# A change to a kernel

A Trainium2 kernel in raw Bass. Each change is traced through the code before it is run; then its result is given, and at the end why.

## The inputs

From the reference program:

~~~python
D_MODEL = 1024
BATCH = 1
SEQ = 1024
DEPTH = 2
N_MIXERS = 2
N_GDN_LAYERS = (DEPTH + N_MIXERS - 1) // N_MIXERS
N_GLA_LAYERS = DEPTH // N_MIXERS
CHUNK = 64
CONV_K = 4
GDN_HEADS = 8
GDN_DK = 128
GDN_DV = 256
GDN_KEY = GDN_HEADS * GDN_DK
GDN_VAL = GDN_HEADS * GDN_DV
GDN_QKV = 2 * GDN_KEY + GDN_VAL
GDN_IN = GDN_QKV + GDN_VAL + 2 * GDN_HEADS
GLA_HEADS = 4
GLA_DK = 128
GLA_DV = 256
GLA_KEY = GLA_HEADS * GLA_DK
GLA_VAL = GLA_HEADS * GLA_DV
GLA_RANK = 16
GLA_GATE_NORM = 16.0
GLA_IN = 2 * GLA_KEY + 2 * GLA_VAL + GLA_RANK
DEEP_ALPHA = (2.0 * DEPTH) ** 0.25
DEEP_BETA = (8.0 * DEPTH) ** -0.25
LN_EPS = 1e-5
RMS_EPS = 1e-6
L2_EPS = 1e-6
DEPTH_2 = 1
N_META = 16
BLOCK = 128
PAD = BLOCK - N_META
WINDOW = 128
A_HEADS = 8
A_KV_HEADS = 2
A_HEAD_DIM = 64
B_HEADS = 8
B_HEAD_DIM = 64
B_Q_RANK = 256
B_KV_RANK = 128
IDX_HEADS = 4
IDX_DIM = 64
TOPK_MAX = 256
N_BUCKETS = 32
MAX_DISTANCE = 128
TOTAL_HEADS = A_HEADS + B_HEADS
EPS = 1e-6
NEG = -1e30
def setup_inputs(seed=0):
    out = dict(first_inputs(seed))
    for name, value in second_inputs(seed + 1).items():
        if name != "x":
            out[name + "_2"] = value
    return out
def setup_inputs(seed=0):
    import zlib
    import numpy as np
    out = dict(_drawn_inputs(seed))
    spreads = {}
    factors = {'gdn_norm_w': 8.0,
     'gla_b_gk': 4.798,
     'gla_norm_w': 8.0,
     'attn_norm_g_2': 3.48,
     'b_gates_2': 8.0,
     'q_norm_g_2': 8.0,
     'kv_norm_g_2': 7.266,
     'idx_k_ln_g_2': 6.475,
     'idx_k_ln_b_2': 8.0,
     'sinks_2': 64.0,
     'rel_bias_2': 2.988,
     'ffn_norm_g_2': 6.584}
    for name, (base, spread) in spreads.items():
        noise = np.random.default_rng([zlib.crc32(name.encode()), seed]).standard_normal(out[name].shape)
        drawn = base * np.exp(spread * noise) if base else spread * noise
        out[name] = jnp.asarray(drawn.astype(out[name].dtype))
    for name, factor in factors.items():
        out[name] = (out[name] * factor).astype(out[name].dtype)
    return out
~~~

## The kernel

This version passes the check below. Parts that the changes do not touch are left out, as marked.

~~~python
import math
from contextlib import ExitStack
import numpy as np
import concourse.bass as bass
from concourse import mybir
F32 = mybir.dt.float32
BF16 = mybir.dt.bfloat16
I32 = mybir.dt.int32
ALU = mybir.AluOpType
ACT = mybir.ActivationFunctionType
AX = mybir.AxisListType
T = 1024
D = 1024
NT = T // 128
NMETA = 16
NKEY = NMETA + T
ALPHA = (2.0 * 2) ** 0.25
NEG = -1e30
FILL = -3.0e38
MARK = -3.3e38
# ... lines 21 to 38 left out
class Queue:
    def __init__(self, sem):
        self.sem, self.ops, self.n, self.seen, self.pending = sem, [], 0, {}, []
    def do(self, fn, after=(), inc=True):
        need = {}
        todo = [*self.pending, after]
        self.pending = []
        while todo:
            t = todo.pop()
            if t is None:
                continue
            if isinstance(t, list) or (isinstance(t, tuple) and not (len(t) == 2 and isinstance(t[1], int))):
                todo += list(t)
                continue
            need[t[0]] = max(need.get(t[0], 0), t[1])
        waits = [(s, v) for s, v in need.items() if self.seen.get(s, 0) < v]
        for s, v in waits:
            self.seen[s] = v
        self.n += bool(inc)
        self.ops.append((waits, fn, inc))
        return (self.sem, self.n)
# ... lines 60 to 64 left out
def program(nc, I, out, stop_after=None):
    ctx = ExitStack()
    with ctx:
# ... lines 68 to 74 left out
        PE, AC, DV, PL, SP = (Queue(sem(f"s_{n}")) for n in ("pe", "act", "dve", "pool", "sp"))
        engines = [PE, AC, DV, PL]
        def mm(o, l, r, start, stop, after=(), inc=False):
            return PE.do(lambda e: e.matmul(o, l, r, start=start, stop=stop), after, inc)
        def tr(o, i, ident, after=(), inc=False):
            return PE.do(lambda e: e.transpose(o, i, ident), after, inc)
        def act(o, i, f, after=(), bias=0.0, scale=1.0, acc=None):
            if acc is None:
                return AC.do(lambda e: e.activation(o, i, f, bias=bias, scale=scale), after)
            return AC.do(lambda e: e.activation(o, i, f, bias=bias, scale=scale, accum_out=acc), after)
        def ts(o, i, s1, s2, o0, o1=None, after=(), q=None):
            if o1 is None:
                return (q or DV).do(lambda e: e.tensor_scalar(o, i, s1, None, o0), after)
            return (q or DV).do(lambda e: e.tensor_scalar(o, i, s1, s2, o0, o1), after)
        def stt(o, i0, s, i1, o0, o1, after=()):
            return DV.do(lambda e: e.scalar_tensor_tensor(o, i0, s, i1, o0, o1), after)
        def tt(o, i0, i1, op, after=(), q=None):
            return (q or DV).do(lambda e: e.tensor_tensor(o, i0, i1, op), after)
        def cp(o, i, after=()):
            return DV.do(lambda e: e.tensor_copy(o, i), after)
        def red(o, i, op, after=()):
            return DV.do(lambda e: e.tensor_reduce(o, i, AX.X, op), after)
        def recip(o, i, after=()):
            return DV.do(lambda e: e.reciprocal(o, i), after)
        def mset(o, v, after=(), q=None):
            return (q or PL).do(lambda e: e.memset(o, v), after)
        def asel(o, i, pattern, base, mult, op, fill, after=()):
# ... lines 102 to 104 left out
        def dma(o, i, key, after=(), q=None):
            if key not in dma_sems:
                dma_sems[key] = [sem(f"d_{key}"), 0]
            s = dma_sems[key]
            prev = (s[0], s[1]) if s[1] else None
            s[1] += 16
            k = s[0]
            (q or SP).do(lambda e: e.dma_start(o, i).then_inc(sem_names[k], 16), [after, prev], inc=False)
            return (s[0], s[1])
        def marks():
            return [q.last() for q in engines]
# ... lines 116 to 122 left out
        xT = sb("xT", [128, 8, T])
        consts = sb("consts", [128, 5 * 128])
        ident, U, ones, U16 = (consts[:, i * 128:(i + 1) * 128] for i in range(4))
        cm05 = consts[:, 512:640]
# ... lines 127 to 129 left out
        def take(n):
            a = top[0]
            top[0] += n
            assert top[0] <= AR, top[0]
            return arena[:, a:a + n]
        PP = [ctx.enter_context(nc.psum_tensor(f"pp{i}", [128, 1024], F32))[:, :] for i in range(4)]
        bank = [PP[i // 2][:, (i % 2) * 512:(i % 2) * 512 + 512] for i in range(8)]
        freed = [None] * 8
        class Banks:
            def __init__(self, ids, pair=False):
                self.ids, self.at, self.pair = ids, 0, pair
            def get(self):
                i = self.ids[self.at % len(self.ids)]
                self.at += 1
                both = [2 * i, 2 * i + 1] if self.pair else [i]
                w = []
                for b in both:
                    assert freed[b] != "held", b
                    w.append(freed[b])
                    freed[b] = "held"
                return (PP[i] if self.pair else bank[i]), w, both
        def give(both, t):
            for b in both:
                freed[b] = t
# ... lines 154 to 172 left out
        def drop(s, t):
            load_next(s, t)
# ... lines 175 to 178 left out
        def sm(n):
            a = cursor[0]
            cursor[0] += n
            assert cursor[0] <= 832, cursor[0]
            return small[:, a:a + n]
# ... lines 184 to 190 left out
        tcm = mset(cm05, -0.5)
# ... lines 192 to 197 left out
        def rsqrt(o, i, after=()):
            n = i.shape[-1]
            return tt(o, i, cm05[0:i.shape[0], 0:n], ALU.pow, [after, tcm], q=PL)
        def interleave(gens):
            live = list(gens)
            while live:
                for g in list(live):
                    for _ in range(g[1]):
                        try:
                            next(g[0])
                        except StopIteration:
                            live.remove(g)
                            break
# ... lines 211 to 213 left out
        st = {}
# ... lines 215 to 250 left out
        def gated_norm(o, t_o, rq, gs, t_gs, scr, scr_free, tiny, key):
            ss, ms, r, f = tiny
# ... lines 253 to 262 left out
            for j in range(2):
                c = slice(j * 256, (j + 1) * 256)
                t2 = stt(gs[:, c], o[:, c], f[:, j:j + 1], gs[:, c], ALU.mult, ALU.mult, [t, t_gs, t_o])
            st[key] = t2
            return t2, tss
        def layer_norm_tile(n, g_row, b_row, t_rows, tiny):
            stats, mv, r = tiny[n % 2]
            v = y[:, n, :]
            ta = [DV.do(lambda e, c=c: e.bn_stats(stats[:, c * 6:c * 6 + 6], v[:, c * 512:c * 512 + 512]),
# ... lines 272 to 277 left out
            t_n, t_y = [], []
# ... lines 279 to 292 left out
        def rms_rows(src, dst, p, t_src, dst_free, tn, n_feat, eps=1e-6):
            ss, ms, r = tn
            t = act(dst, src, ACT.Square, [t_src, dst_free], acc=ss[0:p, :])
            t = ts(ms[0:p, :], ss[0:p, :], 1.0 / n_feat, eps, ALU.mult, ALU.add, t, q=PL)
            t = rsqrt(r[0:p, :], ms[0:p, :], t)
            return act(dst, src, ACT.Copy, [t], scale=r[0:p, 0:1])
        def to_xT(n, src, t_src, ring, free, gcol=None):
# ... lines 300 to 326 left out
        S = take(512)
# ... lines 328 to 401 left out
        def feature_tile(w, c, width, pairs, after):
            got = []
            run(feature_steps(w, c, width, pairs, after, got))
            return got
# ... lines 406 to 409 left out
        group_end = None
        for g in range(4):
            wqk, t_wqk, s_qk = slab("gdn_qk", g)
            wv, t_wv, s_v = slab("gdn_v", g)
            pairs = Banks([0, 1], pair=True)
# ... lines 415 to 422 left out
            def finish_v(i, a, acc, t_s):
# ... lines 424 to 426 left out
                hd = 2 * g + i // 2
# ... lines 428 to 445 left out
            def convolve(i, w_, t_w, c):
# ... lines 447 to 456 left out
                acc = accs[a]
# ... lines 458 to 489 left out
            t2 = tt(pj(s_kbe), pj(s_A), two(eg), ALU.mult, t)
            t3 = tt(pj(s_kd), two(ekd), rk, ALU.mult, t2)
# ... lines 492 to 499 left out
            def t_phase(n):
                p = n % 2
                cs = slice(n * 128, (n + 1) * 128)
# ... lines 503 to 522 left out
                for j in range(2):
                    c = slice(j * 128, (j + 1) * 128)
                    t_kd.append(act(kd[p][:, c], b[:, c], ACT.Copy, [tp1, prev2, t_all, rr, t_kbe],
                                    scale=pj(s_kd)[:, n, j:j + 1]))
# ... lines 527 to 555 left out
                tA = [act(A[:, j * 128:(j + 1) * 128], b[:, j * 128:(j + 1) * 128], ACT.Copy, [tp, t_sc, prev, tA0],
                          scale=pj(s_A)[:, n, j:j + 1]) for j in range(2)]
# ... lines 558 to 576 left out
                for l in range(1, 7):
# ... lines 578 to 594 left out
                    lo = 0 if l < 6 else 256
# ... lines 596 to 605 left out
            def recur(n, fin):
                p = n % 2
                cs = slice(n * 128, (n + 1) * 128)
                ready = rec[("T", n)]
                X = XX[p]
                rb = rec["banks"]
# ... lines 612 to 623 left out
                if n:
# ... lines 625 to 629 left out
                    t_o1 = [act(o1s[:, j * 256:(j + 1) * 256], b[:, j * 256:(j + 1) * 256], ACT.Copy,
                                [tp, rec.get("o1_read"), group_end],
                                scale=v3(eg)[:, n, h0 + j:h0 + j + 1]) for j in range(2)]
# ... lines 633 to 708 left out
        def finish(t_out):
# ... lines 710 to 719 left out
            def _(e):
# ... lines 721 to 724 left out
            def _(e):
                play(PE, e)
            @block.vector
            def _(e):
                play(DV, e)
            @block.scalar
            def _(e):
                play(AC, e)
            @block.gpsimd
            def _(e):
                play(PL, e)
        def dump():
            o3 = out.rearrange("(n p) d -> p n d", p=128)
            return [dma(o3, y[:, :, :], "out", [st["y"], barrier()])]
# ... lines 739 to 749 left out
        qe, kd, AT, eb = ([take(256), take(256)] for _ in range(4))
        ob, S, oT = (take(512) for _ in range(3))
# ... lines 752 to 754 left out
        t_mi = dma(mi, I["imasks"], "mi", group_end)
        wlow = wba[:, :]
        t_wlow = dma(wlow, I["w_low"], "w_ba", group_end)
        wup = rows[0:17, 0:512]
        t_wup = [dma(rows[0:16, 0:512], I["w_up"], "wup", group_end), dma(rows[16:17, 0:512], I["b_gk"], "bgk", group_end)]
        ss_, ms_, r_, f_ = (sm(2) for _ in range(4))
        nwg = sm(2)
        t_nwg = ts(nwg, nwg, 0.5, None, ALU.mult, None, dma(nwg, I["gla_nw"], "gla_nw", group_end))
        gcol = sm(8)
        t_g = dma(gcol, I["attn_g"], "attn_g", group_end)
        tiny = [(sm(1), sm(1), sm(1)) for _ in range(2)]
        hn_free = [None, None]
        low_b, low_w, low_h = Banks([2], pair=True).get()
        t_one = mset(lowT[0:32, :], 1.0, group_end)
        def low_rank(hf):
            for k in range(8):
                tp = mm(low_b[0:16, hf * 512:hf * 512 + 512], wlow[:, k * 16:(k + 1) * 16], xT[:, k, hf * 512:hf * 512 + 512],
                        k == 0, k == 7, [low_w, t_wlow, st["xT"][hf * 4:hf * 4 + 4]], k == 7)
            return tp
        t_z = [mset(AT[0], 0.0, group_end), mset(AT[1], 0.0, group_end)]
        for g in range(2):
            wqk, t_wqk, s_qk = slab("gla_qk", g)
            wv, t_wv, s_v = slab("gla_v", g)
            pairs = Banks([0, 1], pair=True)
            ring = Banks([6, 7])
            t_gk, t_qk = [], []
            def put_qk(i, b, tp, h):
                t_qk.append(act(qk[:, i, :], b, ACT.Copy, [tp, group_end], scale=128.0 ** -0.5 if i < 2 else 1.0))
                give(h, t_qk[-1])
            if g == 0:
                low_rank(0)
                for i, got in enumerate(feature_pair(wqk, 0, 128, 512, pairs, t_wqk, rest_of_gdn)):
                    put_qk(i, *got)
                tp = low_rank(1)
                t_low = act(lowT[0:16, :], low_b[0:16, :], ACT.Copy, [tp, t_one])
                give(low_h, t_low)
            for n in range(8):
                b, w, h = ring.get()
# ... lines 793 to 801 left out
            t_gk = stt(g2, g2, 0.0, x2, ALU.min, ALU.subtract, t)
            for i in range(len(t_qk), 4):
                got = feature_tile(wqk, i * 128, 512, pairs, t_wqk)
                put_qk(i, *got)
            drop(s_qk, got[1])
            ring = Banks([4, 5])
            t_vs = []
            def values_steps():
                for n in range(8):
                    b, w, h = ring.get()
                    for k in range(8):
                        tp = mm(b, xT[:, k, n * 128:(n + 1) * 128], wv[:, k * 512:(k + 1) * 512], k == 0, k == 7,
                                [w, t_wv, st["xT"][n]], k == 7)
# ... lines 815 to 818 left out
                if g == 0:
                    drop(s_v, tp)
# ... lines 821 to 825 left out
            fill_ring = Banks([0, 1])
            tb = Banks([2, 3, 4, 5])
            rec = {"banks": Banks([6, 7])}
            hn = [slots[s_v][:, 2048:3072], slots[s_v][:, 3072:4096]]
            def t_phase(n):
                p = n % 2
                cs = slice(n * 128, (n + 1) * 128)
# ... lines 833 to 839 left out
                t_b = act(bb, b[:, 0:256], ACT.Copy, [tp, prev])
# ... lines 841 to 843 left out
                t = [ts(kdf[:, j * 128:(j + 1) * 128], bb[:, j * 128:(j + 1) * 128], bb[:, j * 128 + 127:j * 128 + 128],
                        None, ALU.subtract, None, [t_b, prev]) for j in range(2)]
                t_ek = act(kdf, kdf, ACT.Exp, t, scale=-1.0)
                e3 = kdf.rearrange("p (j c) -> p j c", j=2)
                t_qe = tt(qe[p].rearrange("p (j c) -> p j c", j=2), qk[:, 0:2, cs],
                          eb[p].rearrange("p (j c) -> p j c", j=2), ALU.mult, [t_eb, t_qk, prev2])
                t_kf = tt(kdf.rearrange("p (j c) -> p j c", j=2), qk[:, 2:4, cs], e3, ALU.mult, [t_ek, t_qk, prev])
                yield
                b, w, h = tb.get()
                for j in range(2):
                    tp = tr(b[:, j * 128:(j + 1) * 128], kdf[:, j * 128:(j + 1) * 128], ident, [w, t_kf], j == 1)
                t_kd = act(kd[p], b[:, 0:256], ACT.Copy, [tp, prev2])
# ... lines 856 to 858 left out
                for j in range(2):
                    tp = mm(b[:, j * 128:(j + 1) * 128], qk[:, 2 + j, cs], qk[:, j, cs], True, True, [w, t_qk], j == 1)
                A3 = AT[p].rearrange("p (j c) -> p j c", j=2)
                def pick(l, b, h, tp, t_at):
                    m = mi[:, l, :].unsqueeze(1).to_broadcast([128, 2, 128])
                    d = b[:, 0:256].rearrange("p (j c) -> p j c", j=2)
                    t = DV.do(lambda e: e.copy_predicated(A3, m, d), [tp, t_at, t_mi, prev2, t_z])
# ... lines 866 to 870 left out
                def prepare(l):
                    m_ = 1 << l
                    x_ = 128 // m_
# ... lines 874 to 876 left out
                    ref = bv[:, :, 0, m_ - 1:m_].to_broadcast([128, x_, m_])
                    t_e = [tt(Fv[:, :, 0, :], ref, bv[:, :, 0, :], ALU.subtract, [t_b, t_F[l % 2]]),
                           tt(Fv[:, :, 1, :], bv[:, :, 1, :], ref, ALU.subtract, [t_b, t_F[l % 2]])]
                    t_e = act(F_, F_, ACT.Exp, t_e)
                    t_f = []
                    for half, lo in ((0, 2), (1, 0)):
                        for j in range(2):
                            src = qk[:, lo + j, cs].rearrange("p (x t m) -> p x t m", t=2, m=m_)[:, :, half, :]
                            xs = slice(j * (x_ // 2), (j + 1) * (x_ // 2))
                            t_f.append(tt(Fv[:, xs, half, :], src, Fv[:, xs, half, :], ALU.mult, [t_e, t_qk]))
# ... lines 887 to 902 left out
            def recur(n, fin):
                p = n % 2
                ready = rec[("T", n)]
                rb = rec["banks"]
                t_S = rec.get("S")
                b, w, h = rb.get()
# ... lines 909 to 921 left out
                if n < 7:
                    b, w, h = rb.get()
# ... lines 924 to 927 left out
                    if n:
                        t_s = [stt(S[:, j * 256:(j + 1) * 256], S[:, j * 256:(j + 1) * 256],
                                   eb[p][:, j * 128 + 127:j * 128 + 128], b[:, j * 256:(j + 1) * 256], ALU.mult, ALU.add,
# ... lines 931 to 944 left out
            def norm(n, ring):
                yield from layer_norm_tile(n, *st["rows"], st["t_rows"], ln_tiny)
                for _ in range(3):
                    yield
                d = n % 2
                t = rms_rows(y[:, n, :], hn[d], 128, st["y"][n], [hn_free[d], st["t_v"]], tiny[d], 1024)
                for _ in range(5):
                    yield
                hn_free[d] = to_xT(n, hn[d], t, ring, [st[("gate_mm", n)], t_g], gcol)
            def fill(n):
                if n >= 1:
                    yield from emit_out(n - 1)
                if n + 1 < 8:
                    yield from gate(n + 1)
            def first():
                yield from gate(0)
                yield from recur(0, fin)
            tb = Banks([6, 7])
            interleave([(t_phase(0), 1), (values_steps(), 1)])
            tb = Banks([2, 3, 4] if g == 1 else [2, 3, 4, 5])
            for n in range(8):
                gens = [(recur(n, fin) if n else first(), 1), (fill(n), 1)]
                if n + 1 < 8:
                    gens.insert(0, (t_phase(n + 1), 1))
                if g == 1 and n >= 2:
                    gens.append((norm(n - 2, Banks([5])), 1))
                interleave(gens)
                if n == 6:
                    drop(s_g, st[("gate_mm", 7)])
            run(emit_out(7))
            drop(s_o, fin[-1])
            group_end = marks()
        def rest_of_gla(s_v=s_v):
            interleave([(norm(6, Banks([6])), 1), (norm(7, Banks([7])), 1)])
            drop(s_v, [hn_free, st["y"][7]])
        if stop_after == "gla":
            rest_of_gla()
            finish(dump())
            return
        top[0] = cursor[0] = 0
        scratch_dram = nc.dram_tensor("gates_scratch", (NT, 128, 2048), F32, kind="Internal").ap()
        skew_t = nc.dram_tensor("skew_scratch", (16, 128, 384), F32, kind="Internal")
        skew = skew_t.ap()
        ckvT, akT = take(NKEY), take(NKEY)
        ckv = take(1152).rearrange("p (n c) -> p n c", n=9)
        av = take(1152).rearrange("p (n c) -> p n c", n=9)
        aqT = take(4096).rearrange("p (t c) -> p t c", t=4)
        bqnT = take(2048).rearrange("p (t c) -> p t c", t=2)
        few = take(672)
        free_at = top[0]
        mT = take(128)
# ... lines 996 to 1009 stand in the diff
        t_ikg = [dma(ikg, I["idx_g"].partition_broadcast(128), "ikg", group_end),
                 dma(ikb, I["idx_b"].partition_broadcast(128), "ikb", group_end)]
        t_sink = dma(sink, I["sinks"].partition_broadcast(128), "sink", group_end)
        t_meta = dma(hnb[0][0:16, :], I["meta"], "meta", group_end)
        t_one = mset(relb[0:64, :], 1.0, group_end)
        t_rel = dma(relb[0:32, :], I["rel_bias"], "relb", [group_end, t_one])
        t_oh = [dma(onehot[a], I["onehot"][a], f"oh{a}", group_end) for a in range(2)]
        wf, t_wf, s_work = slab("b_feat", 0)
        pairs = Banks([1, 2], pair=True)
# ... lines 1019 to 1084 stand in the diff
        for src, blocks in ((few, range(0, 4)), (space[:, 2 * NKEY:4096], range(4, 8))):
            at_ = 0
            for i in blocks:
                n = (144 + 128 * i) // 2
                vis.append(src[:, at_:at_ + n].bitcast(BF16))
                at_ += n
        def chunks(n):
            return [(a, min(512, n - a)) for a in range(0, n, 512)]
        at = {}
        idx_b = Banks([3, 6, 7])
        def index_scores(i):
# ... lines 1096 to 1108 stand in the diff
                        t = ts(wk[:, a:a + c], b[:, 0:c], 0.0, s, ALU.max, ALU.mult, [tp, free])
                    else:
                        t2 = act(b[:, 0:c], b[:, 0:c], ACT.Relu, tp)
                        t = stt(wk[:, a:a + c], b[:, 0:c], s, wk[:, a:a + c], ALU.mult, ALU.add, [t2, t])
                    give(h, t)
                    yield
                t_w.append(t)
            diag = wk[:, N - 128:N]
            at[("scores", i)] = asel(diag, diag, [[-1, 128]], 0, 1, ALU.is_ge, FILL, t_w)
        def top_keys(i):
            wk, v = work[i % 2], vis[i]
            N = 144 + 128 * i
            t = at[("scores", i)]
            for r_ in range(TOPK // 8):
                t = DV.do(lambda e: e.max(m8, wk[:, 0:N]), t)
# ... lines 1124 to 1135 stand in the diff
            for i in range(1, 8):
                ahead = index_scores(i + 1) if i < 7 else iter(())
                for cost in top_keys(i):
                    next(ahead, None)
                    yield cost + 0.3
                for _ in ahead:
                    yield 0.5
# ... lines 1143 to 1191 stand in the diff
                    yield 2.6
                b, tp, h = got
# ... lines 1194 to 1200 stand in the diff
                ws, t_ws, s_ws = slab("b_gates", g)
                t_row = dma(rows_b, I["b_gates"][512 * g:512 * g + 512].partition_broadcast(128), "bg",
                            [group_end, gate_row_read])
                for n in range(8):
                    b, w, h = ring.get()
                    for k in range(8):
                        tp = mm(b, xT[:, k, n * 128:(n + 1) * 128], ws[:, k * 512:(k + 1) * 512], k == 0, k == 7,
                                [w, t_ws, st["xT"][n]], k == 7)
                    yield 6.9
                    sg = stage[n_st % 4]
                    t = tt(sg, b, rows_b, ALU.add, [tp, t_row, stage_free[n_st % 4]])
                    gate_row_read = t
                    give(h, t)
                    t = act(sg, sg, ACT.Tanh, t, scale=0.5)
                    t = dma(scratch_dram[n, :, g * 512:(g + 1) * 512], sg, f"gst{n_st % 4}", t)
                    stage_free[n_st % 4] = t
                    t_gate_st.append(t)
                    n_st += 1
                if g < 2:
                    drop(s_ws, tp)
                else:
                    held_slots.append(s_ws)
        def weave(gens):
            clock = [0.0] * len(gens)
            while gens:
                i = min(range(len(gens)), key=lambda j: clock[j])
                try:
                    clock[i] += next(gens[i])
                except StopIteration:
                    del gens[i], clock[i]
        weave([projections(), indices()])
        group_end = barrier()
        top[0] = free_at
        spaces = [[work[0], 0, NKEY], [work[1], 0, NKEY], [arena[:, top[0]:AR], 0, AR - top[0]]]
        spaces += [[slots[s][:, :], 0, 4096] for s in held_slots[1:]]
        def room(n):
            for sp in spaces:
                if sp[1] + n <= sp[2]:
                    sp[1] += n
                    return sp[0][:, sp[1] - n:sp[1]]
            raise AssertionError(n)
        Sb = [room(NKEY) for _ in range(3)]
        TA = room(2048).rearrange("p (j q k) -> p j q k", j=4, q=2)
        TB = room(2048).rearrange("p (h k) -> p h k", h=8)
        PT = [room(1152).rearrange("p (t q) -> p t q", t=9) for _ in range(2)]
        wuq = room(1024)
        wuk = room(512).rearrange("p (t c) -> p t c", t=4)
        wuv = room(512)
# ... lines 1249 to 1251 left out
        sS = [room(512).rearrange("p (q k) -> p q k", q=2) for _ in range(2)]
        PA = [room(512) for _ in range(2)]
        oaT = xT[:, 0:4, :]
        obT = xT[:, 4:8, :]
# ... lines 1256 to 1258 left out
        t_TA = dma(TA.rearrange("p j q k -> p (j q) k"), skewed(0), "TA", [group_end, t_skew])
        t_TB = dma(TB, skewed(1), "TB", [group_end, t_skew])
        t_wu = [dma(wuq, I["w_uq"], "wuq", group_end), dma(wuk.rearrange("p t c -> p (t c)"), I["w_uk"], "wuk", group_end),
                dma(wuv, I["w_uv"], "wuv", group_end)]
        swa_t = [tuple(sm(2) for _ in range(6)) for _ in range(2)]
        mla_t = [tuple(sm(1) for _ in range(3)) for _ in range(3)]
        swa_s, mla_s, mla_p, small_b = Banks([0], pair=True), Banks([3, 4]), Banks([5, 6]), Banks([7, 2])
# ... lines 1266 to 1268 left out
        def swa_scores(m):
            i, j, d, cs, k0, ln, bo = swa_keys(m)
# ... lines 1271 to 1273 left out
            for p in range(2):
                r = slice(64 * p, 64 * p + 64)
                tp = mm(b[:, p * 512:p * 512 + ln], aqT[r, j, cs], akT[r, k0:k0 + ln], True, True, w, p == 1)
            t = stt(s_[:, :, 0:ln], b.rearrange("p (q k) -> p q k", q=2)[:, :, 0:ln], 0.125, TA[:, j, :, bo:bo + ln],
                    ALU.mult, ALU.add, [tp, t_TA, at.get(("sS", d))])
            give(h, t)
            t = red(mx, s_[:, :, 0:ln], ALU.max, t)
            t = tt(mx, mx, sink[:, 2 * j:2 * j + 2], ALU.max, [t, t_sink])
            t = ts(nm, mx, -1.0, None, ALU.mult, None, t)
            te = tt(es, sink[:, 2 * j:2 * j + 2], mx, ALU.subtract, [t, at.get(("sS", d))])
            at[("x", m)] = [act(s_[:, p, 0:ln], s_[:, p, 0:ln], ACT.Exp, t, bias=nm[:, p:p + 1], acc=sm_[:, p:p + 1])
                            for p in range(2)] + [act(es, es, ACT.Exp, te)]
        def swa_scale(m):
            i, j, d, cs, k0, ln, bo = swa_keys(m)
            mx, nm, sm_, es, dn, rd = swa_t[d]
            t = tt(dn, sm_, es, ALU.add, at[("x", m)])
            t = recip(rd, dn, t)
            at[("p", m)] = [ts(sS[d][:, p, 0:ln], sS[d][:, p, 0:ln], rd[:, p:p + 1], None, ALU.mult, None, t, q=PL)
                            for p in range(2)]
        def swa_turn(m):
            i, j, d, cs, k0, ln, bo = swa_keys(m)
# ... lines 1295 to 1297 left out
            for p in range(2):
                tr(b[0:first, p * 256:p * 256 + 128], s_[:, p, 0:first], ident, [w, at[("p", m)]])
                tp = tr(b[:, p * 256 + 128:p * 256 + 256], s_[:, p, first:first + 128], ident, [], p == 1)
# ... lines 1301 to 1303 left out
            if i:
                t = [act(PA[d], b, ACT.Copy, [tp, at.get(("PA", d))])]
            else:
                t = [act(pa[0:16, :, 0, :], bb_[0:16, :, 0, :], ACT.Copy, [tp, at.get(("PA", d))]),
                     act(pa[:, :, 1, :], bb_[:, :, 1, :], ACT.Copy, [tp, at.get(("PA", d))])]
            give(h, t)
            at[("t", m)] = t
        def swa_values(m):
            i, j, d, cs, k0, ln, bo = swa_keys(m)
# ... lines 1313 to 1315 left out
            for p in range(2):
                r = slice(64 * p, 64 * p + 64)
                mm(b[r, 0:128], av[0:first, i, r], pa[0:first, p, 0, :], True, False, [w, at[("t", m)]])
                tp = mm(b[r, 0:128], av[:, i + 1, r], pa[:, p, 1, :], False, True, [], p == 1)
            at[("PA", d)] = tp
            give(h, act(oaT[:, j, cs], b[:, 0:128], ACT.Copy, tp))
        def queries(i):
            cs = slice(i * 128, (i + 1) * 128)
            b, w, h = small_b.get()
            for t_ in range(4):
                for kt in range(2):
                    tp = mm(b[:, t_ * 128:(t_ + 1) * 128], wuq[:, kt * 512 + t_ * 128:kt * 512 + t_ * 128 + 128],
                            bqnT[:, kt, cs], kt == 0, kt == 1, [w, t_wu], t_ == 3 and kt == 1)
            at[("q", i)] = act(qTb.rearrange("p t c -> p (t c)"), b, ACT.Copy, [tp, at.get("qTb")])
            give(h, at[("q", i)])
        def absorbed(i):
            t_q = []
            for odd in range(2):
                b, w, h = small_b.get()
                r = slice(64 * odd, 64 * odd + 64)
                for hh in range(4):
                    tp = mm(b[:, hh * 128:(hh + 1) * 128], wuk[r, hh, :], qTb[r, hh, :], True, True,
                            [w, at[("q", i)]], hh == 3)
                t_q.append(act(qab[i % 2][:, odd:8:2, :], b.rearrange("p (h c) -> p h c", h=4), ACT.Copy,
# ... lines 1340 to 1343 left out
        def keys(k):
            i = k // 8
            tiles = [(0, 0, 16)] + [(t_, 16 + 128 * (t_ - 1), 128) for t_ in range(1, i + 2)]
            return (i, k % 8, Sb[k % 3], 144 + 128 * i, tiles, slice(i * 128, (i + 1) * 128))
        def scores(k):
            i, hd, s_, N, tiles, cs = keys(k)
            k0, ln, bo = (16 + 128 * (i - 1), 256, 0) if i else (0, 144, 112)
            t_s = []
            for a, c in chunks(N):
                b, w, h = mla_s.get()
                tp = mm(b[:, 0:c], qab[i % 2][:, hd, :], ckvT[:, a:a + c], True, True, [w, at[("qa", i)]], True)
                t_s.append(stt(s_[:, a:a + c], b[:, 0:c], 0.125, vis[i][:, a:a + c], ALU.mult, ALU.add,
# ... lines 1356 to 1358 left out
            t = tt(s_[:, k0:k0 + ln], s_[:, k0:k0 + ln], TB[:, hd, bo:bo + ln], ALU.add, [t_s, t_TB])
            nm = mla_t[k % 3][0]
            at[("m", k)] = DV.do(lambda e: e.tensor_reduce(nm, s_[:, 0:N], AX.X, ALU.max, negate=True), [t, t_s])
        def expo(k):
            i, hd, s_, N, tiles, cs = keys(k)
            nm, sm_, rd = mla_t[k % 3]
            at[("x", -1 - k)] = act(s_[:, 0:N], s_[:, 0:N], ACT.Exp, at[("m", k)], bias=nm, acc=sm_)
        def scale(k):
            i, hd, s_, N, tiles, cs = keys(k)
            nm, sm_, rd = mla_t[k % 3]
            t = recip(rd, sm_, at[("x", -1 - k)])
            at[("P", k)] = ts(s_[:, 0:N], s_[:, 0:N], rd, None, ALU.mult, None, t, q=PL)
        def turn_p(k):
            i, hd, s_, N, tiles, cs = keys(k)
            pt, free = PT[k % 2], at.get(("PT", k - 2))
            t_pt = []
            for q0 in range(0, len(tiles), 4):
                some = tiles[q0:q0 + 4]
                b, w, h = mla_p.get()
                for x_, (t_, a, c) in enumerate(some):
                    tp = tr(b[0:c, x_ * 128:(x_ + 1) * 128], s_[:, a:a + c], ident, [w, at[("P", k)]], x_ == len(some) - 1)
                tl = []
                lo = 0
                if some[0][2] == 16:
                    tl.append(act(pt[0:16, 0, :], b[0:16, 0:128], ACT.Copy, [tp, free]))
                    lo = 1
                if lo < len(some):
                    tl.append(act(pt[:, q0 + lo:q0 + len(some), :].rearrange("p t q -> p (t q)"),
                                  b[:, lo * 128:len(some) * 128], ACT.Copy, [tp, free]))
# ... lines 1388 to 1391 left out
        def latent(k):
            i, hd, s_, N, tiles, cs = keys(k)
            b, w, h = small_b.get()
            for t_, a, c in tiles:
                tp = mm(b[:, 0:128], ckv[0:c, t_, :], PT[k % 2][0:c, t_, :], t_ == 0, t_ == i + 1, [w, at[("pt", k)]],
                        t_ == i + 1)
            at[("PT", k)] = tp
            at[("l", k)] = act(lat[k % 2], b[:, 0:128], ACT.Copy, [tp, at.get(("lat", k - 2))])
            give(h, at[("l", k)])
        def raised(k):
            i, hd, s_, N, tiles, cs = keys(k)
            b, w, h = small_b.get()
            r = slice(64 * (k % 2), 64 * (k % 2) + 64)
            at[("lat", k)] = mm(b[r, 0:128], wuv[:, hd * 64:(hd + 1) * 64], lat[k % 2], True, True, [w, at[("l", k)]], True)
            give(h, act(obT[r, hd // 2, cs], b[r, 0:128], ACT.Copy, at[("lat", k)]))
        def attend():
            queries(0)
            absorbed(0)
            for s_ in range(68):
                if 1 <= s_ < 65:
                    scale(s_ - 1)
# ... lines 1413 to 1439 left out
        group_end = barrier()
# ... lines 1441 to 1447 left out
        hnb = [take(1024), take(1024)]
        gcol = sm(8)
        t_g = dma(gcol, I["ffn_g"], "attn_g", group_end)
        tiny = [(sm(1), sm(1), sm(1)) for _ in range(2)]
# ... lines 1452 to 1455 left out
        ring = Banks([0, 1, 2, 3])
        pr = Banks([2, 3], pair=True)
# ... lines 1458 to 1460 left out
        def load_gates(n):
            t_gt[n] = dma(gt[n % 2], scratch_dram[n], f"gst{n % 2}", [gt_free[n % 2], t_gate_st])
        def mix1(n):
            cs = slice(n * 128, (n + 1) * 128)
            t_o = []
            for hf in range(2):
                e = slice(hf * 512, (hf + 1) * 512)
                for src, wt, tw, gofs in ((oaT, wa, t_wa, 0), (obT, wb, t_wb, 1024)):
                    b, w, h = ring.get()
# ... lines 1470 to 1473 left out
                    if gofs == 0:
                        t1 = stt(mx_[n % 2][:, e], g_, 1.0, b, ALU.add, ALU.mult, [tp, t_gt[n], mix_t.get(("T", n - 2))])
                        give(h, t1)
                    else:
                        t2 = stt(mb, g_, 1.0, b, ALU.add, ALU.mult, [tp, t_gt[n], mix_t.get("mb")])
# ... lines 1479 to 1503 left out
        hn_free = [None, None]
# ... lines 1505 to 1524 left out
        group_end = marks()
# ... lines 1526 to 1539 left out
        pairs = Banks([2, 3, 0, 1], pair=True)
        for t0_, nt in FF_HALVES:
            t_a = []
            for i in range(nt // 2):
                ws, t_ws, s_ws = slab("ff_gu", t0_ // 2 + i)
# ... lines 1545 to 1557 left out
            ring = Banks([0, 1, 2, 3])
            for n in range(8):
                for hf in range(2):
                    b, w, h = ring.get()
                    for t_ in range(nt):
                        wt, tw, _ = dn[t_ // 4]
# ... lines 1564 to 1597 left out
def arrays(**a):
# ... lines 1599 to 1607 left out
    li, lo = f["gla_w_in"][0], f["gla_w_out"][0]
# ... lines 1609 to 1612 left out
    for name, g, _ in slab_plan():
# ... lines 1614 to 1694 left out
~~~

## The check

Each version is built for the chip and then run in the instruction-level simulator with its race detector on. The run must end, and the outputs must be finite and agree with the reference within bounds. A version can fail by a data race, a semaphore race, a deadlock, NaN or inf, wrong values, a read of memory that it has not written, or a refusal by the build. The simulator fills memory that was never written with NaN and refuses most reads of bytes that still belong to an earlier tile.

## Change 1, to the kernel above

~~~diff
--- before.py
+++ after.py
@@ -996,14 +996,13 @@
         ikT = take(NKEY)
         iqT = take(2048).rearrange("p (t c) -> p t c", t=2)
         hnb = [take(1024), take(1024)]
-        bqn = take(256)
-        ikn = [take(128), take(128)]
+        bqn = [take(256), take(256)]
         vec = take(768)
         rows_b = vec[:, 0:512]
         vec = [vec[:, 0:384], vec[:, 384:768]]
         qng, iw, sink = sm(2), sm(32).rearrange("p (n h) -> p n h", n=8), sm(8)
         kvg, ikg, ikb = sm(128), sm(64), sm(64)
-        onehot = [hnb[1][0:33, 0:384], hnb[1][0:33, 512:896]]
+        onehot = [bqnT[0:33, 0, 0:384], bqnT[0:33, 0, 512:896]]
         relb = sm(16)
         t_qng = dma(qng, I["q_norm_g"], "qng", group_end)
         t_kvg = dma(kvg, I["kv_norm_g"].partition_broadcast(128), "kvg", group_end)
@@ -1019,66 +1018,74 @@
         feats = feature_pair(wf, 0, 128, 452, pairs, t_wf, rest_of_gla)
         for i, (b, tp, h) in enumerate(feats):
             give(h, act(iqT[:, i, :], b, ACT.Copy, [tp, group_end]))
-        b, tp, h = feature_tile(wf, 256, 452, pairs, t_wf)
-        give(h, act(akT[:, 16:NKEY], b, ACT.Copy, [tp, group_end]))
-        rb = Banks([0, 1])
-        t_skew = []
-        t_vec = [group_end, group_end]
-        for hd in range(16):
-            b, w, h = rb.get()
-            tp = mm(b[:, 0:384], relb[0:33, hd:hd + 1].to_broadcast([33, 128]), onehot[hd // 8], True, True,
-                    [w, t_rel, t_oh, t_one], True)
-            t = act(vec[hd % 2], b[:, 0:384], ACT.Copy, [tp, t_vec[hd % 2]])
-            give(h, t)
-            t_vec[hd % 2] = dma(skew[hd], vec[hd % 2], f"skew{hd % 2}", t)
-            t_skew.append(t_vec[hd % 2])
-        t_oh_read = tp
-        t = rms_rows(hnb[0][0:16, :], hnb[1][0:16, :], 16, t_meta, t_oh_read, [sm(1), sm(1), sm(1)], 1024)
-        b, w, h = rb.get()
+        pairs = Banks([2], pair=True)
+        ring = Banks([0, 1])
+        t = rms_rows(hnb[0][0:16, :], hnb[1][0:16, :], 16, t_meta, group_end, [sm(1), sm(1), sm(1)], 1024)
+        b, w, h = ring.get()
         for k in range(8):
             tp = tr(b[:, k * 16:(k + 1) * 16], hnb[1][0:16, k * 128:(k + 1) * 128], ident[0:16, 0:16], [w, t, tid], k == 7)
         hn_free = [t, tp]
         t_mT = tt(mT.rearrange("p (k c) -> p k c", k=8), b[:, 0:128].rearrange("p (k c) -> p k c", k=8),
                   gcol.unsqueeze(2).to_broadcast([128, 8, 16]), ALU.mult, [tp, t_g, group_end])
         give(h, t_mT)
-        ring = Banks([0, 1])
-        ring3 = Banks([6, 7])
-        stats, mv, rr_ = sm(6), sm(2), sm(2)
-        ik_free = [group_end, group_end]
-        prev_b = None
-        for n in [*range(8), -1]:
-            m = 16 if n < 0 else 128
-            if n < 0:
-                b, w, h = ring.get()
+        stats, mv, rr_ = sm(54), sm(18), sm(18)
+        def index_keys(tiles, m, kn, dst):
+            q = len(tiles)
+            b, w, h = ring.get()
+            for x_, n in enumerate(tiles):
                 for k in range(8):
-                    tp = mm(b[:, 0:16], wf[:, k * 452 + 256:k * 452 + 384], mT[:, k * 16:(k + 1) * 16], k == 0, k == 7,
-                            [w, t_mT], k == 7)
-                give(h, act(akT[:, 0:16], b[:, 0:16], ACT.Copy, [tp, group_end]))
+                    lhs = mT[:, k * 16:(k + 1) * 16] if n < 0 else xT[:, k, n * 128:(n + 1) * 128]
+                    tp = mm(b[0:m, x_ * 128:x_ * 128 + 68], lhs, wf[:, k * 452 + 384:k * 452 + 452], k == 0, k == 7,
+                            [w, t_wf, t_mT if n < 0 else st["xT"][n]], k == 7 and x_ == q - 1)
+            ta = []
+            for x_, n in enumerate(tiles):
+                t = DV.do(lambda e, x_=x_, n=n, b=b: e.bn_stats(stats[0:m, n % 9 * 6:n % 9 * 6 + 6], b[0:m, x_ * 128:x_ * 128 + 64]),
+                          tp)
+                ta.append(DV.do(lambda e, n=n: e.bn_aggr(mv[0:m, n % 9 * 2:n % 9 * 2 + 2], stats[0:m, n % 9 * 6:n % 9 * 6 + 6]), t))
+            o = tiles[0] % 9 * 2
+            t = ts(rr_[0:m, o:o + 2 * q], mv[0:m, o:o + 2 * q], 1e-6, None, ALU.add, None, ta)
+            t = rsqrt(rr_[0:m, o:o + 2 * q], rr_[0:m, o:o + 2 * q], t)
+            t_w = []
+            for x_, n in enumerate(tiles):
+                if n >= 0:
+                    t_w.append(ts(iw[0:m, n, :], b[0:m, x_ * 128 + 64:x_ * 128 + 68], 1.0 / 16.0, None, ALU.mult, None,
+                                  [tp, group_end]))
+            t_n = []
+            for x_, n in enumerate(tiles):
+                o = n % 9 * 2
+                t_n.append(ts(kn[0:m, x_ * 128:x_ * 128 + 64], b[0:m, x_ * 128:x_ * 128 + 64], mv[0:m, o:o + 1],
+                              rr_[0:m, o + 1:o + 2], ALU.subtract, ALU.mult, [t, hn_free]))
+            give(h, [t_n, t_w])
+            k3 = kn[0:m, 0:q * 128].rearrange("p (q c) -> p q c", q=q)
+            def wide(v):
+                return v[0:m, :].unsqueeze(1).to_broadcast([m, q, 64])
+            t = tt(k3[:, :, 0:64], k3[:, :, 0:64], wide(ikg), ALU.mult, [t_n, t_ikg])
+            t1 = tt(k3[:, :, 64:128], k3[:, :, 0:64], wide(ikb), ALU.add, t)
+            t = tt(k3[:, :, 0:64], k3[:, :, 0:64], wide(ikb), ALU.add, [t, t1])
+            yield
+            b, w, h = ring.get()
+            for x_ in range(q):
+                tp = tr(b[:, x_ * m:(x_ + 1) * m], kn[0:m, x_ * 128:(x_ + 1) * 128], ident[0:m, 0:m], [w, t, t1], x_ == q - 1)
+            t = act(dst, b[:, 0:q * m], ACT.Copy, [tp, group_end])
+            give(h, t)
+        def window_keys():
+            b, w, h = pairs.get()
+            for hf in range(2):
+                for k in range(8):
+                    tp = mm(b[:, hf * 512:hf * 512 + 512], wf[:, k * 452 + 256:k * 452 + 384],
+                            xT[:, k, hf * 512:hf * 512 + 512], k == 0, k == 7, [w, t_wf, st["xT"]], k == 7)
+                if hf == 0:
+                    yield
+            give(h, act(akT[:, 16:NKEY], b, ACT.Copy, [tp, group_end]))
             b, w, h = ring.get()
             for k in range(8):
-                lhs = mT[:, k * 16:(k + 1) * 16] if n < 0 else xT[:, k, n * 128:(n + 1) * 128]
-                tp = mm(b[0:m, 0:68], lhs, wf[:, k * 452 + 384:k * 452 + 452], k == 0, k == 7,
-                        [w, t_wf, t_mT if n < 0 else st["xT"][n]], k == 7)
-            kn = ikn[n % 2]
-            t = DV.do(lambda e, b=b, m=m: e.bn_stats(stats[0:m, :], b[0:m, 0:64]), [tp, prev_b])
-            t = DV.do(lambda e, m=m: e.bn_aggr(mv[0:m, :], stats[0:m, :]), t)
-            t = ts(rr_[0:m, 0:1], mv[0:m, 1:2], 1e-6, None, ALU.add, None, t)
-            t = rsqrt(rr_[0:m, 1:2], rr_[0:m, 0:1], t)
-            t = ts(kn[0:m, 0:64], b[0:m, 0:64], mv[0:m, 0:1], rr_[0:m, 1:2], ALU.subtract, ALU.mult,
-                   [t, ik_free[n % 2]])
-            prev_b = t
-            t_iw = ts(iw[0:m, n, :], b[0:m, 64:68], 1.0 / 16.0, None, ALU.mult, None, [tp, group_end]) if n >= 0 else t
-            give(h, [t, t_iw])
-            t = tt(kn[0:m, 0:64], kn[0:m, 0:64], ikg[0:m, :], ALU.mult, [t, t_ikg])
-            t1 = tt(kn[0:m, 64:128], kn[0:m, 0:64], ikb[0:m, :], ALU.add, t)
-            t = tt(kn[0:m, 0:64], kn[0:m, 0:64], ikb[0:m, :], ALU.add, [t, t1])
-            b, w, h = ring3.get()
-            t_tr = tr(b[:, 0:m], kn[0:m, :], ident[0:m, 0:m], [w, t, t1], True)
-            ik_free[n % 2] = t_tr
-            lo = 0 if n < 0 else 16 + n * 128
-            t_ik = act(ikT[:, lo:lo + m], b[:, 0:m], ACT.Copy, [t_tr, group_end])
-            give(h, t_ik)
-        feat_end = marks()
+                tp = mm(b[:, 0:16], wf[:, k * 452 + 256:k * 452 + 384], mT[:, k * 16:(k + 1) * 16], k == 0, k == 7,
+                        [w, t_mT], k == 7)
+            give(h, act(akT[:, 0:16], b[:, 0:16], ACT.Copy, [tp, group_end]))
+        interleave([(index_keys(range(0, 4), 128, hnb[0][:, 0:512], ikT[:, 16:528]), 1),
+                    (index_keys(range(4, 8), 128, hnb[0][:, 512:1024], ikT[:, 528:NKEY]), 1),
+                    (index_keys([-1], 16, hnb[1][:, 0:128], ikT[:, 0:16]), 1), (window_keys(), 1)])
+        index_ready = marks()
         space = slots[s_work]
         work = [space[:, i * NKEY:(i + 1) * NKEY] for i in range(2)]
         vis = []
@@ -1096,13 +1103,13 @@
             wk = work[i % 2]
             cs = slice(i * 128, (i + 1) * 128)
             N = 144 + 128 * i
-            free = [at.get(("topk", i - 2)), feat_end]
+            free = [at.get(("topk", i - 2)), index_ready]
             t_w = []
             for a, c in chunks(N):
                 for hh in range(4):
                     r = slice(64 * (hh % 2), 64 * (hh % 2) + 64)
                     b, w, h = idx_b.get()
-                    tp = mm(b[:, 0:c], iqT[r, hh // 2, cs], ikT[r, a:a + c], True, True, [w, feat_end], True)
+                    tp = mm(b[:, 0:c], iqT[r, hh // 2, cs], ikT[r, a:a + c], True, True, [w, index_ready], True)
                     yield
                     s = iw[:, i, hh:hh + 1]
                     if hh == 0:
@@ -1124,12 +1131,12 @@
                 t = DV.do(lambda e: e.match_replace(out=wk[:, 0:N], in_to_replace=m8, in_values=wk[:, 0:N],
                                                     imm_value=MARK), t)
                 yield 2 * (N / 960 + 0.06)
-            at[("topk", i)] = ts(v, wk[:, 0:N], MARK, NEG, ALU.not_equal, ALU.mult, [t, feat_end])
+            at[("topk", i)] = ts(v, wk[:, 0:N], MARK, NEG, ALU.not_equal, ALU.mult, [t, index_ready])
             diag = v[:, N - 128:N]
             at[("idx", i)] = asel(diag, diag, [[-1, 128]], 0, 1, ALU.is_ge, NEG, at[("topk", i)])
             yield N / 960
         def indices():
-            t = mset(vis[0], 0.0, feat_end)
+            t = mset(vis[0], 0.0, index_ready)
             at[("idx", 0)] = asel(vis[0][:, 16:144], vis[0][:, 16:144], [[-1, 128]], 0, 1, ALU.is_ge, NEG, t)
             for _ in index_scores(1):
                 yield 0.5
@@ -1143,49 +1150,68 @@
         m8 = sm(8)
         t_gate_st = []
         held_slots = [s_work]
+        t_skew = []
         def projections():
+            t_vec = [group_end, group_end]
+            for hd in range(16):
+                b, w, h = ring.get()
+                tp = mm(b[:, 0:384], relb[0:33, hd:hd + 1].to_broadcast([33, 128]), onehot[hd // 8], True, True,
+                        [w, t_rel, t_oh, t_one], True)
+                t = act(vec[hd % 2], b[:, 0:384], ACT.Copy, [tp, t_vec[hd % 2]])
+                give(h, t)
+                t_vec[hd % 2] = dma(skew[hd], vec[hd % 2], f"skew{hd % 2}", t)
+                t_skew.append(t_vec[hd % 2])
+                yield 0.7
+            t_oh_read = tp
             ws, t_ws, s_ws = slab("b_tok", 0)
             ring2 = Banks([2])
-            stt2 = [sm(2), sm(2), sm(2)]
-            prev_b = group_end
-            for n in range(-1, 8):
-                m = 16 if n < 0 else 128
-                b, w, h = ring.get()
-                for k in range(8):
-                    lhs = mT[:, k * 16:(k + 1) * 16] if n < 0 else xT[:, k, n * 128:(n + 1) * 128]
-                    tp = mm(b[0:m, :], lhs, ws[:, k * 512:(k + 1) * 512], k == 0, k == 7,
-                            [w, t_ws, t_mT if n < 0 else st["xT"][n]], k == 7)
-                yield 6.9
-                ss, ms, r = stt2
-                t1 = act(av[0:m, n + 1, :], b[0:m, 384:512], ACT.Copy, [tp, group_end])
-                t2 = act(bqn[0:m, :], b[0:m, 0:256], ACT.Square, [tp, prev_b], acc=ss[0:m, 0:1])
-                t3 = act(ckv[0:m, n + 1, :], b[0:m, 256:384], ACT.Square, [tp, group_end], acc=ss[0:m, 1:2])
-                t = [ts(ms[0:m, 0:1], ss[0:m, 0:1], 1.0 / 256, 1e-6, ALU.mult, ALU.add, [t2, prev_b], q=PL),
-                     ts(ms[0:m, 1:2], ss[0:m, 1:2], 1.0 / 128, 1e-6, ALU.mult, ALU.add, [t3, prev_b], q=PL)]
-                t = tt(r[0:m, :], ms[0:m, :], cm05[0:m, 0:2], ALU.pow, [t, tcm], q=PL)
-                tb_ = act(bqn[0:m, :], b[0:m, 0:256], ACT.Copy, t, scale=r[0:m, 0:1])
-                tc = act(ckv[0:m, n + 1, :], b[0:m, 256:384], ACT.Copy, [t, tb_, t3], scale=r[0:m, 1:2])
-                give(h, tc)
-                tc = tt(ckv[0:m, n + 1, :], ckv[0:m, n + 1, :], kvg[0:m, :], ALU.mult, [tc, t_kvg], q=PL)
-                yield 0.5
+            stt2 = [[sm(2), sm(2), sm(2)] for _ in range(2)]
+            bq_free = [group_end, [group_end, index_ready]]
+            def turn_tok(n, tb_, tc):
+                q = bqn[n % 2]
                 b, w, h = ring2.get()
                 if n < 0:
                     tp = tr(b[:, 0:16], ckv[0:16, 0, :], ident[0:16, 0:16], [w, tc], True)
                     give(h, act(ckvT[:, 0:16], b[:, 0:16], ACT.Copy, [tp, group_end]))
-                    prev_b = [tb_, tc]
-                    continue
+                    bq_free[n % 2] = [tp, tb_]
+                    return
                 cs = slice(n * 128, (n + 1) * 128)
                 for t_ in range(2):
-                    tr(b[:, t_ * 128:(t_ + 1) * 128], bqn[:, t_ * 128:(t_ + 1) * 128], ident, [w, tb_])
+                    tr(b[:, t_ * 128:(t_ + 1) * 128], q[:, t_ * 128:(t_ + 1) * 128], ident, [w, tb_])
                 tp = tr(b[:, 256:384], ckv[:, n + 1, :], ident, tc, True)
-                t = [act(bqnT[:, t_, cs], b[:, t_ * 128:(t_ + 1) * 128], ACT.Copy, [tp, t_qng, group_end],
+                t = [act(bqnT[:, t_, cs], b[:, t_ * 128:(t_ + 1) * 128], ACT.Copy, [tp, t_qng, t_oh_read],
                          scale=qng[:, t_:t_ + 1]) for t_ in range(2)]
                 t.append(act(ckvT[:, 16 + n * 128:144 + n * 128], b[:, 256:384], ACT.Copy, [tp, group_end]))
                 give(h, t)
-                prev_b = [tp, t, tc]
-            drop(s_ws, tp)
+                bq_free[n % 2] = tp
+            waiting = None
+            for n in range(-1, 8):
+                m = 16 if n < 0 else 128
+                q, free = bqn[n % 2], bq_free[n % 2]
+                b, w, h = ring.get()
+                for k in range(8):
+                    lhs = mT[:, k * 16:(k + 1) * 16] if n < 0 else xT[:, k, n * 128:(n + 1) * 128]
+                    t_mm = mm(b[0:m, :], lhs, ws[:, k * 512:(k + 1) * 512], k == 0, k == 7,
+                              [w, t_ws, t_mT if n < 0 else st["xT"][n]], k == 7)
+                if waiting:
+                    turn_tok(*waiting)
+                yield 6.9
+                ss, ms, r = stt2[n % 2]
+                t1 = act(av[0:m, n + 1, :], b[0:m, 384:512], ACT.Copy, [t_mm, group_end])
+                t2 = act(q[0:m, :], b[0:m, 0:256], ACT.Square, [t_mm, free], acc=ss[0:m, 0:1])
+                t3 = act(ckv[0:m, n + 1, :], b[0:m, 256:384], ACT.Square, [t_mm, group_end], acc=ss[0:m, 1:2])
+                t = [ts(ms[0:m, 0:1], ss[0:m, 0:1], 1.0 / 256, 1e-6, ALU.mult, ALU.add, [t2, free], q=PL),
+                     ts(ms[0:m, 1:2], ss[0:m, 1:2], 1.0 / 128, 1e-6, ALU.mult, ALU.add, [t3, free], q=PL)]
+                t = tt(r[0:m, :], ms[0:m, :], cm05[0:m, 0:2], ALU.pow, [t, tcm], q=PL)
+                tb_ = act(q[0:m, :], b[0:m, 0:256], ACT.Copy, t, scale=r[0:m, 0:1])
+                tc = act(ckv[0:m, n + 1, :], b[0:m, 256:384], ACT.Copy, [t, tb_, t3], scale=r[0:m, 1:2])
+                give(h, [tc, t1])
+                tc = tt(ckv[0:m, n + 1, :], ckv[0:m, n + 1, :], kvg[0:m, :], ALU.mult, [tc, t_kvg], q=PL)
+                waiting = (n, tb_, tc)
+            yield 0.5
+            turn_tok(*waiting)
+            drop(s_ws, t_mm)
             ws, t_ws, s_ws = slab("b_aq", 0)
-            pairs = Banks([2], pair=True)
             for i in range(4):
                 got = []
                 for _ in feature_steps(ws, i * 128, 512, pairs, t_ws, got):
@@ -1194,7 +1220,7 @@
                 give(h, act(aqT[:, i, :], b, ACT.Copy, [tp, group_end]))
             drop(s_ws, tp)
             stage = [hnb[i][:, j * 512:(j + 1) * 512] for i in range(2) for j in range(2)]
-            stage_free = [[hn_free, t_oh_read]] * 4
+            stage_free = [index_ready] * 4
             gate_row_read = t_vec
             n_st = 0
             for g in range(4):
~~~

### Trace

1. Inventory in diff order.
- Allocations: `bqn` becomes two 256-column tiles and `ikn` goes. `onehot` moves from `hnb[1]` to `bqnT[0:33, 0, 0:384]` and `512:896`.
- Feature block: `pairs = Banks([2], pair=True)`, `ring = Banks([0, 1])`; the skew loop leaves. `stats, mv, rr_` grow to 54/18/18. `index_keys` (batched tiles, staged in `hnb`) and `window_keys` run under `interleave`; `feat_end` becomes `index_ready`.
- `index_scores`, `top_keys`, `indices`: renamed wait only.
- `projections`: skew loop first, `turn_tok` delayed one tile, `stt2` and `bqn` doubled, outer `ring` and `pairs` reused, `stage_free = [index_ready] * 4`.

2. Space. Arena: before 256 + 2·128 = 512 columns, after 2·256 = 512, so `vec` and everything later keep their offsets. Small columns grow by 80 + 6. Printed `sm` calls after the reset: 2+32+8+128+64+64+16 = 314, +3, +90, +8, +12 = 427, well under 832.
Could the larger `stats` overlap the old `gcol`, still read for `mT` and by `norm(6)`, `norm(7)`? GLA offsets are left out. No failure shows in the printed lines.

3. `onehot` in `bqnT`. The DMAs wait `group_end`. Is it overwritten before its last read? Readers are the 16 matmuls at the head of `projections`; the writer is `act(bqnT[:, t_, cs], ...)` with `[tp, t_qng, t_oh_read]`, where `t_oh_read` is the sixteenth, incremented matmul. That wait closes the write-after-read. Whether the tail of GLA still uses those arena bytes depends on omitted `take` lines.

4. `hnb`. `rms_rows(hnb[0][0:16, :], hnb[1][0:16, :], ...)` reads `hnb[0]` and writes `hnb[1]`. `kn` is `hnb[0]` halves for tiles 0–7 and `hnb[1][:, 0:128]` for the meta tile. First `kn` writes wait `hn_free = [t, tp]`: the last ACT reader of `hnb[0]` and the last PE reader of `hnb[1]`. Both are covered. The `hnb[1]` region is no longer loaded with one-hots, so `group_end` suffices for its first write.

5. `interleave` by hand, for banks. Trip 1: generator 0 gets bank 0, gives it before `yield`; generator 1 bank 1, given; meta generator bank 0 again, waiting `t_n, t_w` of generator 0; `window_keys` holds pair 2 (banks 4, 5) and yields. Trip 2: generator 0 gets bank 1, then generator 1 bank 0, meta bank 1, window finishes the pair and gets bank 0. Each `get` follows a `give`, so `assert freed[b] != "held"` is not hit. Every wait names a ticket already emitted, so no cyclic wait arises among the printed instructions.

6. Matmuls in `index_keys`: columns `x_*128` to `+68`, largest end 452, inside one bank. Does a later `start` harm earlier tiles in the bank? The Trainium skill's PSUM page says `first_mm` clears bits, not data, and each group is finished before the next begins. The increment is at `k == 7 and x_ == q - 1`, and matmuls complete in order, so `tp` covers all four.

7. Statistics, values by hand, tiles 0–3. `bn_stats` writes `stats[:, 0:24]`; `bn_aggr` writes `mv[:, 0:8]`, pairs (mean, variance): `mv[0:m, o:o + 1]` is later subtracted, so even columns are means. Then `t = ts(rr_[0:m, o:o + 2 * q], mv[0:m, o:o + 2 * q], 1e-6, None, ALU.add, None, ta)` with `o = 0`, `q = 4` covers columns 0–7, means included. The removed code added eps only to `mv[0:m, 1:2]`.

8. Next line: `rsqrt(rr_[0:m, o:o + 2 * q], rr_[0:m, o:o + 2 * q], t)`, which is `tt(o, i, cm05[...], ALU.pow, ...)` with exponent -0.5 on the Pool queue. What are the even operands? `mean + 1e-6`, where the mean is over the 64 raw index-key features of one token, a projection with no positivity. Across 128 partitions and 9 tiles, negative means are to be expected on any realistic draw. A negative base to -0.5 has no real value, so NaN is written into even columns of `rr_`. The Trainium skill does not say how this op treats a negative base; ordinary arithmetic gives NaN.

9. Is that NaN consumed? `ts(kn..., mv[0:m, o:o + 1], rr_[0:m, o + 1:o + 2], ALU.subtract, ALU.mult, ...)` with per-tile `o = n % 9 * 2` reads only odd columns of `rr_`. So `kn`, `ikT` and the outputs stay finite. The NaN is an intermediate result of a real instruction; the check names NaN as a failure in itself, and the run writes it on every schedule.

10. Rest of `index_keys`: the third operation reads `[t, t1]`, so the `0:64` overwrite follows the `64:128` copy. Transposes wait `t, t1`; destinations are `16:528`, `528:1040`, `0:16`, together the 1040 columns of `ikT`. `index_ready = marks()` follows all of it and covers the last PE reads of `wf` before `work` reuses the slab.

11. `projections`. Skew: `vec[hd % 2]` waits its previous DMA; `rows_b` later waits `gate_row_read = t_vec`. Token loop: n = -1 uses slot 1, `turn_tok(-1)` is emitted inside n = 0 and sets `bq_free[1]` before n = 1 reads it. n = 2 takes `bq_free[0]` set by `turn_tok(0)` in n = 1. The last, `turn_tok(7)`, follows the loop. Its transposes wait `tb_`, `tc`, so `free` also covers `ss`, `ms`, `r` of the same parity. `give(h, [tc, t1])` names ACT's last reader; `t_mm` carries its increment at `k == 7`.

12. Banks under `weave`: projections use 0, 1, 2 and pair 4–5; `idx_b` uses 3, 6, 7. They are disjoint. `stage_free = [index_ready]` covers the `kn` transposes in `hnb`.

13. Weighing. Ordering, banks and bytes hold in the printed lines. The one fault is the widened `rsqrt` over mean columns, met early and independent of schedule. Only a check blind to intermediates would let it through, since the column is discarded. The forecast is a stop on NaN at that Pool `pow`.

Verdict before the run: it produces NaN or inf (chance of passing: 22 in 100).

### Result

The version passed the check.

## Why change 1 passed

A near version failed with a data race:

~~~text
PsumBankConflict: PSUM bank conflict (core 0): DVE READ(pp0) and the earlier PE WRITE(pp0) both use PSUM bank 0, partitions 0-31, and nothing orders them: the earlier instruction is PE instruction #4499 and engine DVE is only synchronized with PE instructions through #4490.
Prior Instruction I-6162 :  PE Matmult out=[dt.float32@pp0_set+128:[[1024, 128], [1, 68]]] in=[dt.float32@w0_set+384:[[4096, 128], [1, 68]], dt.float32@xT_set+640:[[8192, 128], [1, 128]]] start_tensor_calc=True stop_tensor_calc=False tile_size=(128, 128) tile_position=(0, 0) 
[cut]
~~~

From that version to this one:

~~~diff
--- before.py
+++ after.py
@@ -1040,5 +1040,5 @@
             ta = []
             for x_, n in enumerate(tiles):
-                t = DV.do(lambda e, x_=x_, n=n: e.bn_stats(stats[0:m, n % 9 * 6:n % 9 * 6 + 6], b[0:m, x_ * 128:x_ * 128 + 64]),
+                t = DV.do(lambda e, x_=x_, n=n, b=b: e.bn_stats(stats[0:m, n % 9 * 6:n % 9 * 6 + 6], b[0:m, x_ * 128:x_ * 128 + 64]),
                           tp)
                 ta.append(DV.do(lambda e, n=n: e.bn_aggr(mv[0:m, n % 9 * 2:n % 9 * 2 + 2], stats[0:m, n % 9 * 6:n % 9 * 6 + 6]), t))
~~~

`DV.do` only stores a lambda: `self.ops.append((waits, fn, inc))`; `play(DV, e)` calls it after the program is laid out. `index_keys` later rebinds `b` for its transposes. By Python's closure rule, a `bn_stats` lambda without `b=b` would read that later bank while waiting on the first bank's `tp`. The default `b=b` fixes the bank at definition. Helpers such as `ts` and `tr` fix theirs as parameters.

The near version differs only there. The `mT` transposes take bank 0 first, so generator 0 computes in bank 1 and generator 1 in bank 0; after the yield, generator 0 gets bank 0. The PE write in the message, `pp0_set+128` with `xT_set+640`, is tile 5 (640/128), generator 1, in bank 0. The reader is likely a generator 0 `bn_stats` whose late `b` is bank 0: its wait covers its own matmuls, so DVE is synchronized only through #4490, before #4499. The message decides the conflict; the PSUM page likewise makes two engines on one bank and quadrant a collision.

In the passing version the read and its wait name one bank, and `give(h, [t_n, t_w])` releases it after the last DVE readers, queued behind the statistics.

On a chip. No chip run of this version is shown, and a pass in the simulator leaves that open.

The trace in hindsight. Step 13 stopped the run on a value that step 9 had shown unused: `ts(kn...` takes `rr_[0:m, o + 1:o + 2]`, the odd columns only. It assumed that NaN in a discarded column fails the check, although the check's text asks that "the outputs must be finite". Step 8 also took a NaN from `ALU.pow` on a negative base as given; the result does not show whether one was written.

Step 5's banks are wrong: the `mT` transposes had already called `ring.get()`, so generator 0 starts in bank 1, generator 1 in bank 0, the meta tile in bank 1; after the yield they take 0, 1, 0 and `window_keys` takes bank 1. The no-held conclusion stands. Step 2's 427 stops at `projections`: the printed `swa_t` and `mla_t` lines take 24 + 9 small columns more, which still fits 832.

No step visited the `b=b` in the `bn_stats` lambda, where the deferred `fn` and the second `b, w, h = ring.get()` showed the real risk.

To carry over. When a change puts deferred lambdas into a generator that reuses a buffer name, check that each lambda binds the buffer at definition. Follow a suspect intermediate to a consumer before forecasting failure from it.
